# A change to a kernel

A Trainium2 kernel in raw Bass. Each change is traced through the code before it is run; then its result is given, and at the end why.

## The inputs

From the reference program:

~~~python
D_MODEL = 1024
BATCH = 1
SEQ = 512
DEPTH = 2
PLE_DIM = 256
EPS = 1e-6
BLOCK = 128
SB_HEADS = 8
SB_DIM = 64
SB_WIDTH = SB_HEADS * SB_DIM
HG_HEADS = 4
HG_DK = 128
HG_DV = 128
HG_QK = HG_HEADS * HG_DK
HG_V = HG_HEADS * HG_DV
HG_CHUNK = 64
AB_SPLITS = [SB_WIDTH] * 3 + [HG_QK] * 2 + [HG_V] * 2
AB_IN = sum(AB_SPLITS)
AB_OUT = SB_WIDTH + HG_V
SW_HEADS = 16
SW_KV_HEADS = 4
SW_DIM = 64
SW_GROUP = SW_HEADS // SW_KV_HEADS
WINDOW = 128
C_IN = (SW_HEADS + 2 * SW_KV_HEADS) * SW_DIM
C_OUT = SW_HEADS * SW_DIM
N_BUCKETS = 32
MAX_DISTANCE = 128
D_FF = 2816
CONV_W = 3
N_EVEN = (DEPTH + 1) // 2
N_ODD = DEPTH // 2
DEPTH_2 = 1
CHUNK = 64
Q_BLOCK = 128
DIFF_HEADS = 8
DIFF_DH = 64
DIFF_W = DIFF_HEADS * 2 * DIFF_DH
CH_HEADS = 8
CH_DH = 64
CH_W = CH_HEADS * CH_DH
CH_LEFT = 8
REL_CLIP = 128
PEER_HEADS = 8
PEER_NKEYS = 128
PEER_NEXP = PEER_NKEYS * PEER_NKEYS
PEER_DKEY = 128
PEER_TOPK = 16
PEER_BLOCK = 128
IN_COLS = sum(IN_SIZES)
_drawn_inputs = setup_inputs
def setup_inputs(seed=0):
    out = dict(first_inputs(seed))
    for name, value in second_inputs(seed + 1).items():
        if name != "x":
            out[name + "_2"] = value
    return out
def setup_inputs(seed=0):
    import zlib
    import numpy as np
    out = dict(_drawn_inputs(seed))
    spreads = {}
    factors = {'mix_norm': 3.307,
     'hg_out_norm': 5.742,
     'q_norm': 8.0,
     'k_norm': 8.0,
     'sinks': 8.0,
     'ffn_norm': 3.113,
     'ffn_conv_b': 3.078,
     'ple_norm': 8.0,
     'norm1_w_2': 6.333,
     'b_gate_2': 8.0,
     'diff_lq1_2': 8.0,
     'diff_lk1_2': 5.402,
     'diff_lq2_2': 4.599,
     'diff_lk2_2': 3.41,
     'diff_subln_w_2': 8.0,
     'chunk_rel_bias_2': 8.0,
     'norm2_w_2': 8.0,
     'peer_wq_2': 6.434,
     'peer_keys_2': 6.447,
     'peer_u_2': 7.09,
     'peer_v_2': 6.433,
     'final_norm_w_2': 2.782}
    for name, (base, spread) in spreads.items():
        noise = np.random.default_rng([zlib.crc32(name.encode()), seed]).standard_normal(out[name].shape)
        drawn = base * np.exp(spread * noise) if base else spread * noise
        out[name] = __import__('jax').numpy.asarray(drawn.astype(out[name].dtype))
    for name, factor in factors.items():
        out[name] = (out[name] * factor).astype(out[name].dtype)
    return out
~~~

## The kernel

This version passes the check below. Parts that the changes do not touch are left out, as marked.

~~~python
import math
from contextlib import ExitStack, contextmanager
import numpy as np
import concourse.bass as bass
import concourse.mybir as mybir
F32 = mybir.dt.float32
F32R = mybir.dt.float32r
U32 = mybir.dt.uint32
I32 = mybir.dt.int32
ACT = mybir.ActivationFunctionType
ALU = mybir.AluOpType
AX = mybir.AxisListType
P = 128
TOKENS = 512
BLOCKS = TOKENS // P
D_MODEL = 1024
D_TILES = D_MODEL // P
EPS = 1e-6
RING = 2
UNROLL = 4
SLOT_TILES = 16
SLOT = SLOT_TILES * P
SB_HEADS, SB_DIM = 8, 64
HG_HEADS = 4
SW_HEADS, SW_KV = 16, 4
BUCKETS, WINDOW, MAX_DISTANCE = 32, 128, 128
FF_TILES = 2816 // P
CONV = 3
PLE_TILES = 2
# ... lines 30 to 39 stand in the diff
                    distance=TOKENS, level_masks=8 * P, slopes=DIFF_HEADS, eps=1,
                    bucket_rows=2 * WINDOW + P - 1)
COLUMN_WIDTHS = dict(mix0=8, mix1=8, ffn0=8, ffn1=8, ple0=8, ple1=8, norm1=8, norm2=8, final=8,
                     hg_norm=1, q_norm=1, k_norm=1, subln=1, lb=HG_HEADS, b_gate=16,
                     conv0=3 * 44, conv1=3 * 44, conv_b0=44, conv_b1=44,
                     sinks=SW_HEADS, lambdas=4 * 64, rel_bias=SW_HEADS)
def offsets(widths):
    at, out = 0, {}
# ... lines 48 to 51 left out
CONST_AT, CONST_N = offsets(CONST_WIDTHS)
COLUMN_AT, COLUMN_N = offsets(COLUMN_WIDTHS)
# ... lines 54 to 84 left out
    def __init__(self, tensor=None, vector=None, scalar=None, meet=True):
        self.tensor, self.vector, self.scalar, self.meet = tensor, vector, scalar, meet
class Split:
    def __init__(self, memory, tiles):
        self.memory, self.tiles = memory, tiles
    def high(self, n):
        return cut(self.memory, n * TOKENS, TOKENS)
    def low(self, n):
        return cut(self.memory, n * TOKENS + self.tiles * TOKENS, TOKENS)
    def __call__(self, n):
        return self.high(n), self.low(n)
def cut(ap, start, size):
    return ap[:, bass.ds(start, size)]
def after(signals):
    return signals + 1
def over_slots(eng, first, count, step):
    rounds = count // UNROLL if count >= 2 * UNROLL else 0
# ... lines 102 to 107 left out
def split_product(k, out, left, right, start, stop):
    for n, (a, b) in enumerate(((0, 0), (1, 0), (0, 1))):
        last = k.nc.tensor.matmul(out, left[a], right[b], start=start and n == 0, stop=stop and n == 2,
                                  skip_group_check=True)
        if n == 0:
            begun = last
    return begun, last
class Core:
    def __init__(self, nc, ctx, dram):
        self.nc, self.ctx, self.dram = nc, ctx, dram
# ... lines 118 to 120 left out
        self.ring = ctx.enter_context(nc.sbuf_tensor("weights_split", [P, RING * 2 * SLOT], F32R))
        self.consts = self.sbuf("constants", [P, CONST_N])
        self.columns = self.sbuf("columns", [P, COLUMN_N])
        self.banks = ctx.enter_context(nc.psum_tensor("banks", [P, 8, 512], F32))
        self.raw_in = [self.sem(f"weights_raw_in_{i}") for i in range(RING)]
        self.high_made = self.sem("weights_high_made")
# ... lines 127 to 131 left out
        self.slots = 0
        self.scopes, self.named = [], 0
    def sbuf(self, name, shape):
        return self.ctx.enter_context(self.nc.sbuf_tensor(name, shape, F32))
# ... lines 136 to 141 left out
    def take(self, columns, dtype=F32):
        self.named += 1
        name = f"memory_{self.named}"
        return self.scopes[-1].enter_context(self.nc.sbuf_tensor(name, [P, columns], dtype))[:, :]
    def take_split(self, tiles):
        return Split(self.take(2 * tiles * TOKENS, F32R), tiles)
    def sem(self, name):
        if self.period is None:
            return self.ctx.enter_context(self.nc.semaphore(name))
        self.period_sems.append(self.period.enter_context(self.nc.semaphore(name)))
        return self.period_sems[-1]
    def sem_from_one(self, name):
        self.from_one.append(self.sem(name))
        return self.from_one[-1]
    def plan(self, periods):
        stages, before = [], []
# ... lines 158 to 166 left out
        for period, _ in before:
# ... lines 168 to 172 left out
        def tensor(pe):
            for sem in cleared:
                pe.sem_clear(sem)
            for sem in from_one:
                pe.sem_inc(sem, 1)
        return tensor
    def const(self, name):
        at, width = CONST_AT[name]
        return self.consts[:, at:at + width]
    def column(self, name, index=None):
        at, width = COLUMN_AT[name]
# ... lines 184 to 186 left out
    def tile(self, place, n):
        at = place * 2 * SLOT + n * P
        return self.ring[:, at:at + P], self.ring[:, at + SLOT:at + SLOT + P]
    def hold(self, eng):
        eng.sem_inc(self.held, 1)
    def take_slots(self, count):
        first = self.slots
        self.slots += count
        return first
    def slot_begins(self, pe, place, turn):
        pe.wait_ge(self.weights_ready[place], turn + 1)
    def release_previous(self, matmul, place):
        matmul.then_inc(self.weights_used[(place - 1) % RING], 1)
def projection(k, name, n_tiles, ktiles, source, evacuate, engine="scalar", banks=(0, 1, 2, 3), meet=False):
    slots = n_tiles * ktiles // SLOT_TILES
    per_slot = SLOT_TILES // ktiles
    first = k.take_slots(slots)
# ... lines 204 to 220 left out
        def step(j, slot, place, turn):
            for n in range(per_slot):
                tile = slot * per_slot + n
                eng.wait_ge(bank_filled, tile + 1)
                evacuate(eng, k.banks[:, banks[(j * per_slot + n) % nb], :], tile).then_inc(bank_free, 1)
        over_slots(eng, first, slots, step)
    return Stage(tensor=tensor, meet=meet, **{engine: reader})
def token_projection(k, name, slots, source, out, width, meet=False):
    first = k.take_slots(slots)
    filled, free = k.sem(name + "_banks_filled"), k.sem(name + "_banks_free")
# ... lines 231 to 247 left out
        rows = out.rearrange("p (b n) -> p b n", b=BLOCKS)
        def step(j, slot, place, turn):
            act.wait_ge(filled, slot + 1)
            k.nc.scalar.activation(rows[:, :, bass.ds(slot * 256, 256)], both[j % 2][:, :, :],
                                   ACT.Copy).then_inc(free, 1)
# ... lines 253 to 256 left out
def copy_into(k, memory, scale=1.0):
    def evacuate(act, bank, tile):
        return k.nc.scalar.activation(cut(memory, tile * TOKENS, TOKENS), bank, ACT.Copy, scale=scale)
    return evacuate
def add_to_residual(k):
    def evacuate(dve, bank, tile):
        h = cut(k.h, tile * TOKENS, TOKENS)
        return k.nc.vector.tensor_tensor(h, bank, h, ALU.add)
    return evacuate
def norm(k, name, gain, out):
# ... lines 267 to 269 left out
    squared, summed, totalled, rooted, ready, scaled, high_made = (
        k.sem(f"{name}_{s}") for s in ("squared", "summed", "totalled", "rooted", "ready", "scaled", "high_made"))
# ... lines 272 to 301 left out
    def tensor(pe):
        pe.wait_ge(summed, D_TILES - 1)
        k.nc.tensor.matmul(k.banks[:, 0, :], k.const("ones"), total, start=True, stop=True).then_inc(totalled, 1)
    return Stage(tensor=tensor, vector=vector, scalar=scalar)
def split_stage(k, name, source, tiles, out):
    high_made = k.sem(name + "_high_made")
    def scalar(act):
        for n in range(tiles):
            k.nc.scalar.activation(out.high(n), cut(source, n * 512, 512), ACT.Copy).then_inc(high_made, 1)
    def vector(dve):
        for n in range(tiles):
# ... lines 313 to 318 stand in the diff
    stages = [norm(k, name + "_norm", name, hn)]
    act_in = k.take_split(FF_TILES)
    gate, up = k.take(2 * 512), k.take(2 * 512)
    filled, free = k.sem(name + "_pair_filled"), k.sem(name + "_pair_free")
    conv_done, silu_done, multiplied, high_made, low_made, dve_order = (k.sem(f"{name}_{s}") for s in (
        "conv_done", "silu_done", "multiplied", "high_made", "low_made", "vector_order"))
    first = k.take_slots(FF_TILES)
    taps, bias = f"conv{layer}", f"conv_b{layer}"
    def tensor(pe):
        def step(j, slot, place, turn):
            k.slot_begins(pe, place, turn)
            pe.wait_ge(free, slot + 1)
            for n in range(2):
                for kk in range(D_TILES):
                    begun, mm = split_product(k, k.banks[:, 2 * (j % 2) + n, :], k.tile(place, n * D_TILES + kk),
# ... lines 334 to 338 left out
    def vector(dve):
        dve.sem_inc(free, 2)
        def step(j, slot, place, turn):
# ... lines 342 to 363 left out
            half = slice(p * 512, (p + 1) * 512)
            k.nc.vector.tensor_tensor(up[:, half], gate[:, half], up[:, half], ALU.mult).then_inc(multiplied, 1)
            dve.wait_ge(high_made, slot + 1)
            k.nc.vector.tensor_tensor(act_in.low(slot), up[:, half], act_in.high(slot).bitcast(F32),
                                      ALU.subtract).then_inc(low_made, 1)
            dve.wait_ge(low_made, slot + 1)
        over_slots(dve, first, FF_TILES, step)
    def scalar(act):
        def step(j, slot, place, turn):
            p = j % 2
            act.wait_ge(conv_done, slot + 1)
            half = slice(p * 512, (p + 1) * 512)
            k.nc.scalar.activation(gate[:, half], gate[:, half], ACT.Silu).then_inc(silu_done, 1)
            act.wait_ge(multiplied, slot + 1)
# ... lines 378 to 408 stand in the diff
            add_to_residual(k)(dve, k.banks[:, n, :], n)
    return stages + [up_stage, Stage(tensor=down_tensor, vector=down_vector)]
def layer_embedding(k, layer):
    name = f"ple{layer}"
    hn = k.take_split(D_TILES)
    embedding, gates, product = k.take(PLE_TILES * 512), k.take(D_TILES * 512), k.take(512)
    embedding_split = k.take_split(PLE_TILES)
    loaded, order = k.sem(name + "_embedding_in"), k.sem(name + "_product_order")
    def load(act):
        act.dma_start(embedding.rearrange("p (c t) -> p c t", c=PLE_TILES), k.dram["p"][layer]).then_inc(loaded, 16)
    def gate(act, bank, tile):
# ... lines 420 to 430 left out
    gated = projection(k, name + "_gate", D_TILES, D_TILES, hn, gate, meet=True)
    mixed = projection(k, name + "_mix", D_TILES, PLE_TILES, embedding_split, add, engine="vector", meet=True)
    return [loading, normed, split_stage(k, name + "_embedding", embedding, PLE_TILES, embedding_split), gated, mixed]
def turn(k, name, source, width, tiles, finish, engine="scalar"):
    filled, free = k.sem(name + "_turned"), k.sem(name + "_turn_free")
    def tensor(pe):
        for n, tile in enumerate(tiles):
            if n >= 4:
                pe.wait_ge(free, n - 3)
            for b in range(BLOCKS):
                mm = k.nc.tensor.transpose(k.banks[:, n % 4, b * P:(b + 1) * P],
                                           source[:, b * width + tile * P:b * width + (tile + 1) * P],
                                           k.const("ident"))
            mm.then_inc(filled, 1)
# ... lines 445 to 449 left out
def turn_split(k, name, source, width, tiles, out, scale=1.0, gain=None, gate=None):
    filled, high_made, low_made, scaled = (k.sem(f"{name}_{s}") for s in ("turned", "high_made", "low_made", "scaled"))
    gated = k.take(len(tiles) * 512) if gate is not None else None
    def tensor(pe):
        for n, tile in enumerate(tiles):
            if n >= 4:
                pe.wait_ge(low_made, n - 3)
            for b in range(BLOCKS):
                mm = k.nc.tensor.transpose(k.banks[:, n % 4, b * P:(b + 1) * P],
                                           source[:, b * width + tile * P:b * width + (tile + 1) * P],
                                           k.const("ident"))
            mm.then_inc(filled, 1)
# ... lines 462 to 489 left out
    at = [0, 512, 896, 1152]
# ... lines 491 to 495 left out
    (staged, scored, absolute, exped, logged, summed, raw_sum, exponent_ready, weights_done, attended, emptied) = (
        (k.sem_from_one if s in ("scored", "emptied") else k.sem)("stick_" + s) for s in ("staged", "scored", "absolute", "exp_neg", "log1p", "softplus", "softplus_raw",
                                      "exponent", "weights", "attended", "emptied"))
    pairs = SB_HEADS // 2
# ... lines 500 to 570 left out
    activated, order, floors = k.sem("hgrn_activated"), k.sem("hgrn_gates_order"), k.sem("hgrn_lower_bound")
# ... lines 572 to 605 left out
    halves = [64, 32, 16, 8, 4, 2, 1]
# ... lines 607 to 613 left out
     state_ready, attended, emptied, end_order, q_dec, k_dec) = (
# ... lines 615 to 710 left out
        mm = k.nc.tensor.matmul
# ... lines 712 to 752 left out
    def vector(dve):
        v = k.nc.vector
        dve.wait_ge(rooted, 1)
        v.tensor_reduce(sums, temp.rearrange("p (c n) -> p c n", n=width), AX.X, ALU.add).then_inc(order, 1)
        dve.wait_ge(rooted, 2)
        v.reciprocal(rstd, deviation).then_inc(order, 1)
        dve.wait_ge(order, 2)
        v.scalar_tensor_tensor(out=v3, in0=v3, scalar=scale, in1=rstd.unsqueeze(2).broadcast_to([P, count, width]),
                               op0=ALU.mult, op1=ALU.mult)
# ... lines 762 to 787 left out
        stages.append(Stage(scalar=gather))
# ... lines 789 to 798 left out
    count = len(units)
# ... lines 800 to 804 left out
    turned = [k.take(span) for _ in range(2)]
# ... lines 806 to 965 left out
    spread_done, made, copied, written = (k.sem("window_bias_" + s) for s in ("spread", "made", "copied", "written"))
    def vector(dve):
        v = k.nc.vector
        v.tensor_copy(spread[0:BUCKETS + 1, :].rearrange("p (h n) -> p h n", h=SW_HEADS),
                      k.column("rel_bias")[0:BUCKETS + 1, :].unsqueeze(2).broadcast_to([BUCKETS + 1, SW_HEADS, P])
                      ).then_inc(spread_done, 1)
        for h in range(SW_HEADS):
            dve.wait_ge(made, h + 1)
            if h >= 2:
                dve.wait_ge(written, 16 * (h - 1))
            v.tensor_copy(row[h % 2], k.banks[:, h % 2, 0:pitch]).then_inc(copied, 1)
    def tensor(pe):
        pe.wait_ge(spread_done, 1)
        for h in range(SW_HEADS):
            if h >= 2:
                pe.wait_ge(copied, h - 1)
            k.nc.tensor.matmul(k.banks[:, h % 2, 0:pitch], spread[0:BUCKETS + 1, h * P:(h + 1) * P],
                               k.const("bucket_rows")[0:BUCKETS + 1, :], start=True, stop=True).then_inc(made, 1)
# ... lines 984 to 994 left out
    rows = k.take(CH_HEADS * pitch)
    loaded, built, written = (k.sem("chunk_bias_" + s) for s in ("loaded", "built", "written"))
# ... lines 997 to 999 left out
    def vector(dve):
        dve.wait_ge(loaded, 16)
        k.nc.vector.tensor_copy(rows3[:, :, 0:flat], table3[:, :, 0:1].broadcast_to([P, CH_HEADS, flat])).then_inc(built, 1)
        k.nc.vector.tensor_copy(rows3[:, :, flat:pitch], table3[:, :, 0:pitch - flat]).then_inc(built, 1)
# ... lines 1004 to 1017 left out
        hn = k.take_split(D_TILES)
        stages = [norm(k, "mix1_norm", "mix1", hn),
                  projection(k, "c_heads", 10, D_TILES, hn, copy_into(k, heads)),
                  token_projection(k, "c_values", 1, hn, values, 256, meet=True)]
# ... lines 1022 to 1072 left out
    units, which = [], []
    for tile in range(2):
        for half in range(2):
# ... lines 1076 to 1081 left out
    def load(dve, i):
        if dve is None:
            return 2
        return [k.nc.vector.tensor_copy(q_heads, cut(heads, i * 1024, 1024)),
                k.nc.vector.tensor_copy(k_head, cut(key_pairs, i * 512, 512))]
# ... lines 1087 to 1104 left out
def branches(k):
# ... lines 1106 to 1110 left out
        hn = k.take_split(D_TILES)
        stages = [norm(k, "norm1", "norm1", hn),
                  projection(k, "in_heads", 24, D_TILES, hn, copy_into(k, heads)),
                  token_projection(k, "in_values", 6, hn, values, 1536, meet=True)]
# ... lines 1115 to 1120 left out
    made, exped = k.sem("lambda_made"), k.sem("lambda_exped")
# ... lines 1122 to 1137 left out
    stages.append(Stage(vector=lambda_vector, scalar=lambda_scalar))
    units = []
    for n in range(BLOCKS):
        for half in range(2):
# ... lines 1142 to 1172 left out
    stages.append(Stage(vector=table_vector, scalar=table_scalar))
    units_c, which = [], []
    for half in range(2):
# ... lines 1176 to 1195 left out
    operand = k.take_split(D_TILES)
    norm_again = norm(k, "norm1_again", "norm1", operand)
    gates, product = k.take(2 * 4096), k.take(512)
# ... lines 1199 to 1205 left out
    def second(dve, bank, tile):
# ... lines 1207 to 1211 left out
        k.nc.vector.tensor_tensor(m, product, m, ALU.add).then_inc(order, 1)
        return dve.drain()
    chunk_operand = Split(operand.memory, 4)
    stages += [norm_again,
               projection(k, "gate_d", 8, 8, operand, gate(0)),
               projection(k, "gate_c", 8, 8, operand, gate(8), banks=(4, 5, 6, 7), meet=True),
               split_stage(k, "branch_d_operand", mixed_d, 8, operand),
               projection(k, "branch_d", 8, 8, operand, first, engine="vector", meet=True),
               split_stage(k, "branch_c_operand", mixed_c, 4, chunk_operand),
               projection(k, "branch_c", 8, 4, chunk_operand, second, engine="vector", meet=True),
# ... lines 1222 to 1228 stand in the diff
    best = k.take(lists * TOPK)
    index, index_f = k.take(lists * TOPK), k.take(lists * TOPK)
    sums = [k.take(PEER_HEADS * TOPK * TOPK) for _ in range(2)]
    picked = k.take(PEER_HEADS * TOPK)
    pick, row_col, row_col_f = k.take(P), k.take(2 * P), k.take(2 * P)
    match, product = k.take(2048), k.take(2048)
    chosen = k.take(3 * P)
    shifted, exped_s, total, inverse = k.take(P), k.take(P), k.take(8), k.take(8)
    (loaded, staged, scored, copied, order, exp_in, exp_out, ready, turned_up, emptied) = (
        (k.sem_from_one if s in ("scored", "chosen", "copied", "emptied", "turned") else k.sem)("route_" + s) for s in (
        "keys_in", "staged", "scored", "copied", "order", "to_exp", "exped", "chosen", "turned", "emptied"))
    best4 = best.rearrange("p (s h r) -> p h s r", h=PEER_HEADS, s=2)
    index4 = index_f.rearrange("p (s h r) -> p h s r", h=PEER_HEADS, s=2)
# ... lines 1242 to 1247 stand in the diff
            a.activation(q_block.rearrange("p (h t) -> p h t", h=D_TILES),
                         queries.rearrange("p (h t) -> p h t", h=D_TILES)[:, :, bass.ds(b * P, P)],
                         ACT.Copy).then_inc(staged, 1)
            act.wait_ge(scored, after(b + 1))
# ... lines 1252 to 1259 stand in the diff
                             ACT.Copy).then_inc(emptied, 1)
    def tensor(pe):
        pe.wait_ge(loaded, 16)
        with pe.Fori(0, BLOCKS) as b:
            pe.wait_ge(staged, b + 1)
            pe.wait_ge(copied, after(b * 4))
            for h in range(PEER_HEADS):
                for s in range(2):
                    rows = slice(64 * s, 64 * s + 64)
                    mm = k.nc.tensor.matmul(k.banks[:, 2 * s + h // 4, h % 4 * P:(h % 4 + 1) * P],
# ... lines 1270 to 1275 stand in the diff
                mm = k.nc.tensor.transpose(k.banks[:, 4, n * P:(n + 1) * P], chosen[:, n * P:(n + 1) * P],
                                           k.const("ident"))
            mm.then_inc(turned_up, 1)
    def vector(dve):
        v = k.nc.vector
        steps = 19
        with dve.Fori(0, BLOCKS) as b:
# ... lines 1283 to 1288 left out
            def ranked(count, width, values, spare, top, where):
                def of(memory, n, size):
                    return memory[:, n * size:(n + 1) * size]
                for n in range(count):
                    last = v.max(of(top, n, TOPK)[:, 0:8], of(values, n, width))
# ... lines 1294 to 1317 left out
            for s in range(2):
# ... lines 1319 to 1324 left out
                last = v.tensor_reduce(chosen[:, s * P:(s + 1) * P], product.rearrange("p (n c) -> p n c", c=TOPK),
# ... lines 1326 to 1329 left out
            v.tensor_tensor(shifted.rearrange("p (h r) -> p h r", h=PEER_HEADS), picked3,
                            picked3[:, :, 0:1].broadcast_to(by_head), ALU.subtract).then_inc(exp_in, 1)
            dve.wait_ge(exp_out, b + 1)
            exps = exped_s.rearrange("p (h r) -> p h r", h=PEER_HEADS)
            then(v.tensor_reduce(total, exps, AX.X, ALU.add))
            then(v.reciprocal(inverse, total))
            v.tensor_tensor(chosen[:, 2 * P:3 * P].rearrange("p (h r) -> p h r", h=PEER_HEADS), exps,
# ... lines 1337 to 1510 stand in the diff
def load_inputs(k):
    def scalar(act):
        act.dma_start(k.consts[:, :], k.dram["consts"]).then_inc(k.inputs_in, 16)
        act.dma_start(k.columns[:, :], k.dram["columns"]).then_inc(k.inputs_in, 16)
        act.dma_start(k.h[:, :], k.dram["x"]).then_inc(k.inputs_in, 16)
        act.wait_ge(k.inputs_in, 48)
    return Stage(scalar=scalar)
def store(k, source):
    stored = k.sem("stored")
# ... lines 1520 to 1523 left out
def program(nc, dram, stop=None):
# ... lines 1525 to 1536 left out
        stages = k.plan(periods)
# ... lines 1538 to 1550 left out
            def load(place, slot, turn):
                if turn is not None:
                    sp.wait_ge(k.weights_ready[place], turn)
                sp.dma_start(k.raw[:, place * SLOT:(place + 1) * SLOT],
                             dram["weights"][bass.ds(slot, 1)].rearrange("s p n -> (s p) n")
                             ).then_inc(k.raw_in[place], 16)
# ... lines 1557 to 1592 left out
def weight_stream(a):
# ... lines 1594 to 1604 left out
    tiles = [feature(parts[n], 8) for n in (0, 1, 3, 4, 6, 2, 5)]
# ... lines 1606 to 1610 left out
    tiles += [feature(c, 8), feature(a["c_w_out"][0], 8)] + layer_rest(1)
    qd, kd, vd, qc, kc, vc, gd, gc = np.split(w2, np.cumsum([1024] * 3 + [512] * 3 + [1024] * 2)[:-1], axis=1)
    tiles += [feature(w, 8) for w in (qd, kd, qc, kc, vd, vc, gd, gc)]
    tiles += [feature(a["w_branch_diff_2"][0], 8), feature(a["w_branch_chunk_2"][0], 4),
# ... lines 1615 to 1626 stand in the diff
    def down(v):
        return v.reshape(-1, P).T
    def rows(v):
# ... lines 1630 to 1645 left out
def host_arrays(a):
    keys = a["peer_keys_2"][0].transpose(1, 3, 0, 2).reshape(P, PEER_HEADS * PEER_KEYS)
    table = a["chunk_rel_bias_2"][0][:, ::-1].reshape(1, -1)
    return {"x": feature_major(a["x"][0], D_TILES), "consts": constants(), "columns": column_array(a),
            "weights": weight_stream(a), "peer_keys": np.ascontiguousarray(keys),
            "p": np.stack([feature_major(a["p"][i, 0], PLE_TILES).reshape(P, PLE_TILES, TOKENS) for i in range(2)]),
            "chunk_table": np.ascontiguousarray(np.broadcast_to(table, (P, table.size)))}
def build(nc, shapes, stop=None):
    dram = {n: nc.dram_tensor(f"in_{n}", s, F32, kind="ExternalInput").ap() for n, s in shapes.items()}
# ... lines 1655 to 1660 stand in the diff
    import concourse.bacc as bacc
    from concourse.bass_utils import run_bass_kernel_spmd
    arrays = host_arrays({n: np.asarray(v) for n, v in inputs.items()})
# ... lines 1664 to 1668 left out
~~~

## The check

Each version is built for the chip and then run in the instruction-level simulator with its race detector on. The run must end, and the outputs must be finite and agree with the reference within bounds. A version can fail by a data race, a semaphore race, a deadlock, NaN or inf, wrong values, a read of memory that it has not written, or a refusal by the build. The simulator fills memory that was never written with NaN and refuses most reads of bytes that still belong to an earlier tile. The race detector takes semaphore waits and drains, with what follows from them, as order. Queue order serves between TensorE's matmuls and transposes, except in the row-tile case below; on another engine it does not order a compute instruction's write after an earlier compute instruction's read, whatever the distance. It also counts as data races, when nothing orders them, two engines on one PSUM bank and 32-partition quadrant, reads included; two matmuls from different row tiles of one tiling mode into one bank and quadrant; and two Pool instructions in which different Q7 cores both read or both write the same 16 partitions, the cores being counted from each operand's start partition. A wait on an engine's compute instruction covers its earlier compute instructions. Most reads of SBUF or PSUM bytes last written under another tensor's name are refused, padding included.

## Change 1, to the kernel above

~~~diff
--- before.py
+++ after.py
@@ -30,10 +30,12 @@
 DIFF_HEADS = 8
 CH_HEADS, REL_CLIP = 8, 128
 PEER_HEADS, PEER_KEYS, TOPK = 8, 128, 16
-GROUP = 4
+GROUP = 8
 GROUPS = PEER_KEYS // GROUP
 CHUNK_TOKENS = 64
 CHUNKS = TOKENS // CHUNK_TOKENS
+ROUTING_PAIRS = 3
+MATRIX_PAIRS = CHUNKS * 2
 LAM_INIT = 0.8 - 0.6 * math.exp(-0.3 * 0)
 NEG = -1e30
 CONST_WIDTHS = dict(ident=P, ones=P, neg_tri=P, neg_ones=P, neg_mask=P, strict=P, head_pair=P, iota=P,
@@ -313,6 +315,32 @@
             dve.wait_ge(high_made, n + 1)
             k.nc.vector.tensor_tensor(out.low(n), cut(source, n * 512, 512), out.high(n).bitcast(F32), ALU.subtract)
     return Stage(vector=vector, scalar=scalar)
+def collect(k, slots, operand, filled, ready=None, used=None):
+    first = k.take_slots(slots)
+    def tensor(pe):
+        def step(position, slot, place, turn, begins=False, ends=False):
+            k.slot_begins(pe, place, turn)
+            for kk in range(2):
+                if ready:
+                    ready(pe, slot, kk)
+                for n in range(D_TILES):
+                    begun, last = split_product(k, k.banks[:, n, :], k.tile(place, kk * D_TILES + n),
+                                                operand(slot, kk, position), kk == 0 and begins, kk == 1 and ends)
+                    if kk == 0 and n == 0:
+                        k.release_previous(begun, place)
+                    if kk == 1 and ends:
+                        last.then_inc(filled, 1)
+                if used and not (kk == 1 and ends):
+                    last.then_inc(used, 1)
+        step(0, 0, first % RING, first // RING, begins=True)
+        rounds = (slots - 2) // UNROLL
+        with pe.Fori(0, rounds) as r:
+            for j in range(UNROLL):
+                g = first + 1 + j
+                step((1 + j) % UNROLL, r * UNROLL + (1 + j), g % RING, r * (UNROLL // RING) + g // RING)
+        for s in range(1 + rounds * UNROLL, slots):
+            step(s % UNROLL, s, (first + s) % RING, (first + s) // RING, ends=s == slots - 1)
+    return tensor
 def feed_forward(k, layer):
     name = f"ffn{layer}"
     hn = k.take_split(D_TILES)
@@ -378,31 +406,8 @@
             k.nc.scalar.activation(act_in.high(slot), up[:, half], ACT.Copy).then_inc(high_made, 1)
         over_slots(act, first, FF_TILES, step)
     up_stage = Stage(tensor=tensor, vector=vector, scalar=scalar)
-    down_first = k.take_slots(FF_TILES // 2)
     down_filled = k.sem(name + "_down_filled")
-    def down_tensor(pe):
-        def step(j, slot, place, turn, last=False):
-            k.slot_begins(pe, place, turn)
-            for kk in range(2):
-                for n in range(D_TILES):
-                    begun, mm = split_product(k, k.banks[:, n, :], k.tile(place, kk * D_TILES + n),
-                                              act_in(slot * 2 + kk), kk == 0 and first_slot, kk == 1 and last)
-                    if kk == 0 and n == 0:
-                        k.release_previous(begun, place)
-                    if kk == 1 and last:
-                        mm.then_inc(down_filled, 1)
-        count = FF_TILES // 2
-        first_slot = True
-        step(0, 0, down_first % RING, down_first // RING)
-        first_slot = False
-        rounds = (count - 2) // UNROLL
-        with pe.Fori(0, rounds) as r:
-            for j in range(UNROLL):
-                g = down_first + 1 + j
-                step(j, r * UNROLL + (1 + j), g % RING, r * (UNROLL // RING) + g // RING)
-        for s in range(1 + rounds * UNROLL, count):
-            g = down_first + s
-            step(0, s, g % RING, g // RING, last=s == count - 1)
+    down_tensor = collect(k, FF_TILES // 2, lambda slot, kk, at: act_in(slot * 2 + kk), down_filled)
     def down_vector(dve):
         for n in range(D_TILES):
             dve.wait_ge(down_filled, n + 1)
@@ -1222,7 +1227,8 @@
                split_stage(k, "out_operand", merged, 8, operand),
                projection(k, "out", 8, 8, operand, add_to_residual(k), engine="vector", meet=True)]
     return stages
-def routing(k, queries, key_table, turned):
+def routing(k, queries, key_table, turned, units):
+    pairs = ROUTING_PAIRS
     lists = 2 * PEER_HEADS
     q_block = k.take(D_TILES * P)
     scores = [k.take(lists * P), k.take(lists * P)]
@@ -1242,6 +1248,7 @@
     quad = [P, PEER_HEADS, TOPK, TOPK]
     def scalar(act):
         a = k.nc.scalar
+        units.start(act)
         act.dma_start(key_table, k.dram["peer_keys"]).then_inc(loaded, 16)
         with act.Fori(0, BLOCKS) as b:
             act.wait_ge(scored, after(b))
@@ -1252,8 +1259,13 @@
             act.wait_ge(ready, after(b))
             for n in range(4):
                 a.activation(scores[0][:, n * 512:(n + 1) * 512], k.banks[:, n, :], ACT.Copy).then_inc(copied, 1)
+            with act.Fori(0, pairs - 1) as pair:
+                for q in range(RING):
+                    units.activate(act, b * pairs + pair, q)
             act.wait_ge(exp_in, b + 1)
             a.activation(exped_s, shifted, ACT.Exp).then_inc(exp_out, 1)
+            for q in range(RING):
+                units.activate(act, b * pairs + (pairs - 1), q)
             act.wait_ge(turned_up, after(b + 1))
             for n in range(3):
                 a.activation(cut(turned, b * P + n * 512, P), k.banks[:, 4, n * P:(n + 1) * P],
@@ -1270,6 +1282,9 @@
                                             q_block[rows, h * P:(h + 1) * P], key_table[rows, h * P:(h + 1) * P],
                                             start=True, stop=True)
             mm.then_inc(scored, 1)
+            with pe.Fori(0, pairs) as pair:
+                for q in range(RING):
+                    units.product(pe, b * pairs + pair, q)
             pe.wait_ge(ready, after(b + 1))
             pe.wait_ge(emptied, after(b * 3))
             for n in range(3):
@@ -1337,174 +1352,185 @@
                             inverse.unsqueeze(2).broadcast_to(by_head), ALU.mult).then_inc(ready, 1)
             assert done[0] == steps, done[0]
     return Stage(tensor, vector, scalar)
-def routing_matrix(k, turned):
+def routing_matrix(k, turned, units):
     batch = 4
-    rows = [k.take(batch * P) for _ in range(2)]
-    cols = [k.take(batch * P) for _ in range(2)]
+    depth = 4
+    rows = [k.take(batch * P) for _ in range(depth)]
+    cols = [k.take(batch * P) for _ in range(depth)]
     staging = k.take(P * CHUNK_TOKENS)
     (rows_ready, cols_ready, made, emptied, stored) = (
         (k.sem_from_one if s in ("made", "stored") else k.sem)("matrix_" + s) for s in (
         "rows", "columns", "made", "emptied", "stored"))
     per_chunk = CHUNK_TOKENS // batch
+    halves = per_chunk // (RING * depth)
     choice_i, choice_j, weight = (turned[:, n * 512:(n + 1) * 512] for n in range(3))
     three = [P, batch, P]
-    def batches(eng, body):
-        with eng.Fori(0, CHUNKS) as chunk:
-            with eng.Fori(0, per_chunk // 2) as pair:
-                for p in range(2):
-                    body(chunk * per_chunk + pair * 2, p)
+    before = BLOCKS * ROUTING_PAIRS
     def vector(dve):
-        dve.sem_inc(made, 1)
-        def body(base, p):
-            dve.wait_ge(made, after(base + p))
-            for t in range(batch):
-                at = base * batch + (p * batch + t)
-                last = k.nc.vector.tensor_scalar(rows[p][:, t * P:(t + 1) * P], k.const("iota"), cut(choice_i, at, 1),
-                                                 cut(weight, at, 1), ALU.is_equal, ALU.mult)
-            last.then_inc(rows_ready, 1)
-            k.nc.vector.tensor_tensor(cols[p].rearrange("p (t n) -> p t n", t=batch),
-                                      k.const("iota").unsqueeze(1).broadcast_to(three),
-                                      cut(choice_j, base * batch + p * batch, batch).unsqueeze(2).broadcast_to(three),
-                                      ALU.is_equal).then_inc(cols_ready, 1)
-        batches(dve, body)
+        dve.sem_inc(made, depth - 1)
+        with dve.Fori(0, CHUNKS * per_chunk // depth) as four:
+            for p in range(depth):
+                base = four * depth + p
+                dve.wait_ge(made, after(base))
+                for t in range(batch):
+                    at = four * (depth * batch) + (p * batch + t)
+                    last = k.nc.vector.tensor_scalar(rows[p][:, t * P:(t + 1) * P], k.const("iota"),
+                                                     cut(choice_i, at, 1), cut(weight, at, 1), ALU.is_equal, ALU.mult)
+                last.then_inc(rows_ready, 1)
+                k.nc.vector.tensor_tensor(cols[p].rearrange("p (t n) -> p t n", t=batch),
+                                          k.const("iota").unsqueeze(1).broadcast_to(three),
+                                          cut(choice_j, four * (depth * batch) + p * batch, batch).unsqueeze(
+                                              2).broadcast_to(three), ALU.is_equal).then_inc(cols_ready, 1)
     def tensor(pe):
-        def body(base, p):
-            pe.wait_ge(rows_ready, base + (p + 1))
-            pe.wait_ge(cols_ready, base + (p + 1))
-            pe.wait_ge(emptied, base + (p + 1))
-            for t in range(batch):
-                s = slice(t * P, (t + 1) * P)
-                mm = k.nc.tensor.matmul(k.banks[:, p, s], rows[p][:, s], cols[p][:, s], start=True, stop=True)
-            mm.then_inc(made, 1)
-        batches(pe, body)
+        with pe.Fori(0, CHUNKS * halves) as pair:
+            for q in range(RING):
+                units.product(pe, pair + before, q)
+                for p in range(depth):
+                    base = pair * (RING * depth) + (q * depth + p)
+                    pe.wait_ge(rows_ready, base + 1)
+                    pe.wait_ge(cols_ready, base + 1)
+                    pe.wait_ge(emptied, base + 1)
+                    for t in range(batch):
+                        s = slice(t * P, (t + 1) * P)
+                        mm = k.nc.tensor.matmul(k.banks[:, p, s], rows[p][:, s], cols[p][:, s], start=True, stop=True)
+                    mm.then_inc(made, 1)
     def scalar(act):
-        act.sem_inc(emptied, 2)
+        act.sem_inc(emptied, depth)
         by_token = staging.rearrange("p (j t) -> p t j", t=CHUNK_TOKENS)
         with act.Fori(0, CHUNKS) as chunk:
-            act.wait_ge(stored, after(chunk * 16))
-            with act.Fori(0, per_chunk // 2) as pair:
-                for p in range(2):
-                    act.wait_ge(made, after(chunk * per_chunk + pair * 2 + (p + 2)))
-                    k.nc.scalar.activation(by_token[:, bass.ds(pair * 2 * batch + p * batch, batch), :],
-                                           k.banks[:, p, :].rearrange("p (t n) -> p t n", t=batch),
-                                           ACT.Copy).then_inc(emptied, 1)
-            act.wait_ge(emptied, chunk * per_chunk + (per_chunk + 2))
+            with act.Fori(0, halves) as half:
+                for q in range(RING):
+                    units.activate(act, chunk * halves + half + before, q)
+                    act.wait_ge(stored, after(chunk * 16))
+                    for p in range(depth):
+                        base = half * (RING * depth) + (q * depth + p)
+                        act.wait_ge(made, after(chunk * per_chunk + base + depth))
+                        k.nc.scalar.activation(by_token[:, bass.ds(half * (RING * depth * batch)
+                                                                   + (q * depth + p) * batch, batch), :],
+                                               k.banks[:, p, :].rearrange("p (t n) -> p t n", t=batch),
+                                               ACT.Copy).then_inc(emptied, 1)
+            act.wait_ge(emptied, chunk * per_chunk + (per_chunk + depth))
             act.dma_start(k.dram["routing"][bass.ds(chunk, 1)].rearrange("c p j t -> (c p) (j t)"),
                           staging).then_inc(stored, 16)
         act.wait_ge(stored, after(CHUNKS * 16))
     return Stage(tensor, vector, scalar)
-def experts(k, hn):
-    hidden = [k.take_split(GROUP) for _ in range(2)]
-    gates = [k.take(GROUP * 512) for _ in range(2)]
-    activated, gated = k.take(2 * 512), k.take(2 * 512)
-    per_group = GROUP * D_TILES // SLOT_TILES
-    u_tiles, v_tiles = SLOT_TILES // D_TILES, SLOT_TILES // GROUP
-    assert per_group == RING
-    first = k.take_slots(GROUPS * 2 * per_group)
-    (filled, free, gelu_done, multiplied, high_made, ready, gates_in, out_filled, out_free) = (
-        (k.sem_from_one if s in ("ready", "out_filled") else k.sem)("experts_" + s) for s in (
-            "filled", "free", "gelu_done", "multiplied", "high_made", "ready", "gates_in", "out_filled", "out_free"))
-    def in_groups(eng, hide, give):
-        hide(0, 0, 0)
-        with eng.Fori(0, GROUPS // 2 - 1) as r:
+class HiddenUnits:
+    def __init__(self, k, hn, buffers):
+        self.k, self.hn, self.buffers = k, hn, buffers
+        self.first = k.take_slots(PEER_KEYS // 2)
+        self.filled, self.activated = k.sem("hidden_filled"), k.sem("hidden_activated")
+        self.written = [k.sem_from_one(f"hidden_written_{q}") for q in range(RING)]
+    def product(self, pe, pair, q):
+        k = self.k
+        place = (self.first + q) % RING
+        k.slot_begins(pe, place, pair + (self.first + q) // RING)
+        for n in range(2):
+            pe.wait_ge(self.activated, pair * 4 + (2 * q + n + 1))
+            for kk in range(D_TILES):
+                begun, last = split_product(k, k.banks[:, 6 + n, :], k.tile(place, n * D_TILES + kk), self.hn(kk),
+                                            kk == 0, kk == D_TILES - 1)
+                if n == 0 and kk == 0:
+                    k.release_previous(begun, place)
+            last.then_inc(self.filled, 1)
+    def start(self, act):
+        act.sem_inc(self.activated, 2)
+    def activate(self, act, pair, q):
+        k = self.k
+        act.wait_ge(self.written[q], after(pair * 16))
+        for n in range(2):
+            act.wait_ge(self.filled, pair * 4 + (2 * q + n + 1))
+            k.nc.scalar.activation(self.buffers[q][:, n * TOKENS:(n + 1) * TOKENS], k.banks[:, 6 + n, :],
+                                   ACT.Gelu).then_inc(self.activated, 1)
+        act.wait_ge(self.activated, pair * 4 + (2 * q + 4))
+        act.dma_start(k.dram["hidden"][bass.ds(pair * RING + q, 1)].rearrange("s p n -> (s p) n"),
+                      self.buffers[q]).then_inc(self.written[q], 16)
+def experts(k, units):
+    gates = [k.take(GROUP * TOKENS) for _ in range(2)]
+    loaded = [k.take(GROUP * TOKENS) for _ in range(2)]
+    gated = k.take(2 * TOKENS)
+    operand = k.take_split(4)
+    before, pairs = BLOCKS * ROUTING_PAIRS + MATRIX_PAIRS, PEER_KEYS // 4
+    (group_in, multiplied, high_made, ready, used, out_filled) = (
+        (k.sem_from_one if s in ("ready", "used") else k.sem)("experts_" + s) for s in (
+            "group_in", "multiplied", "high_made", "ready", "used", "out_filled"))
+    group_in = [group_in, k.sem("experts_group_in_1")]
+    collected = collect(k, PEER_KEYS // 2, lambda slot, kk, at: operand((2 * at + kk) % 4), out_filled,
+                        ready=lambda pe, slot, kk: pe.wait_ge(ready, after(slot * 2 + (kk + 1))), used=used)
+    def tensor(pe):
+        with pe.Fori(before, pairs) as pair:
+            for q in range(RING):
+                units.product(pe, pair, q)
+        for n in range(2):
+            pe.wait_ge(units.activated, 2 * 2 * pairs + (n + 1))
+        collected(pe)
+    def vector(dve):
+        v = k.nc.vector
+        def low(p, e, tile):
+            dve.wait_ge(high_made, tile + 1)
+            v.tensor_tensor(operand.low(e % 4), gated[:, e % 2 * 512:e % 2 * 512 + 512],
+                            operand.high(e % 4).bitcast(F32), ALU.subtract).then_inc(ready, 1)
+            dve.wait_ge(ready, after(tile + 1))
+        with dve.Fori(0, GROUPS // 2) as r:
             for p in range(2):
-                hide(r * 2 + (p + 1), 1 - p, r * 4 + (2 * p + 1))
-                give(r * 2 + p, p, r * 4 + (2 * p + 2))
-        hide(GROUPS - 1, 1, 2 * GROUPS - 3)
-        give(GROUPS - 2, 0, 2 * GROUPS - 2)
-        give(GROUPS - 1, 1, 2 * GROUPS - 1)
-    def tensor(pe):
-        def slots(turn, body):
-            for q in range(per_group):
-                place = (first + q) % RING
-                k.slot_begins(pe, place, turn + (first + q) // RING)
-                body(q, place)
-        def hide(g, p, turn):
-            def body(q, place):
-                for n in range(u_tiles):
-                    tile = u_tiles * q + n
-                    pe.wait_ge(free, g * GROUP + (tile + 1))
-                    for kk in range(D_TILES):
-                        begun, last = split_product(k, k.banks[:, tile, :], k.tile(place, n * D_TILES + kk), hn(kk),
-                                                    kk == 0, kk == D_TILES - 1)
-                        if n == 0 and kk == 0:
-                            k.release_previous(begun, place)
-                    last.then_inc(filled, 1)
-            slots(turn, body)
-        def give(g, p, turn):
-            pe.wait_ge(ready, after(g * GROUP + GROUP))
-            def body(q, place):
-                for n in range(v_tiles):
-                    pe.wait_ge(out_free, g * D_TILES + (v_tiles * q + n + 1))
-                    for e in range(GROUP):
-                        begun, last = split_product(k, k.banks[:, 4 + n, :], k.tile(place, n * GROUP + e),
-                                                    hidden[p](e), e == 0, e == GROUP - 1)
-                        if n == 0 and e == 0:
-                            k.release_previous(begun, place)
-                    last.then_inc(out_filled, 1)
-            slots(turn, body)
-        in_groups(pe, hide, give)
+                dve.wait_ge(group_in[p], r * 32 + 32)
+                gate = gates[p].rearrange("p (c j t) -> p c j t", c=CHUNKS, j=GROUP)
+                for e in range(GROUP + 1):
+                    tile = r * (2 * GROUP) + (p * GROUP + e)
+                    if e < GROUP:
+                        v.tensor_tensor(gated[:, e % 2 * 512:e % 2 * 512 + 512].rearrange("p (c t) -> p c t", c=CHUNKS),
+                                        loaded[p][:, e * 512:(e + 1) * 512].rearrange("p (c t) -> p c t", c=CHUNKS),
+                                        gate[:, :, e, :], ALU.mult).then_inc(multiplied, 1)
+                    if e >= 1:
+                        low(p, e - 1, r * (2 * GROUP) + (p * GROUP + e - 1))
+        for n in range(D_TILES):
+            dve.wait_ge(out_filled, n + 1)
+            add_to_residual(k)(dve, k.banks[:, n, :], n)
     def scalar(act):
-        def hide(g, p, turn):
-            early = isinstance(g, int) and g == 0
-            if not early:
-                act.wait_ge(ready, after(g * GROUP - GROUP))
+        def load(p, group):
             act.dma_start(gates[p].rearrange("p (c n) -> p c n", c=CHUNKS),
                           k.dram["routing"].rearrange("c p j t -> p c (j t)")[
-                              :, :, bass.ds(g * (GROUP * CHUNK_TOKENS), GROUP * CHUNK_TOKENS)]).then_inc(gates_in, 16)
-            for e in range(GROUP + 1):
-                if e < GROUP:
-                    act.wait_ge(filled, g * GROUP + (e + 1))
-                    if not (early and e < 2):
-                        act.wait_ge(multiplied, g * GROUP + (e - 1))
-                    k.nc.scalar.activation(activated[:, e % 2 * 512:e % 2 * 512 + 512], k.banks[:, e, :],
-                                           ACT.Gelu).then_inc(gelu_done, 1)
-                if e >= 1:
-                    f = e - 1
-                    act.wait_ge(multiplied, g * GROUP + (f + 1))
-                    k.nc.scalar.activation(hidden[p].high(f), gated[:, f % 2 * 512:f % 2 * 512 + 512],
+                              :, :, bass.ds(group * (GROUP * CHUNK_TOKENS), GROUP * CHUNK_TOKENS)]
+                          ).then_inc(group_in[p], 16)
+            act.dma_start(loaded[p].rearrange("p (s n) -> p s n", s=GROUP // 2),
+                          k.dram["hidden"].rearrange("s p n -> p s n")[:, bass.ds(group * (GROUP // 2), GROUP // 2), :]
+                          ).then_inc(group_in[p], 16)
+        def groups(r, more):
+            for p in range(2):
+                for e in range(GROUP):
+                    tile = r * (2 * GROUP) + (p * GROUP + e)
+                    act.wait_ge(multiplied, tile + 1)
+                    act.wait_ge(used, after(tile))
+                    k.nc.scalar.activation(operand.high(e % 4), gated[:, e % 2 * 512:e % 2 * 512 + 512],
                                            ACT.Copy).then_inc(high_made, 1)
-        in_groups(act, hide, lambda g, p, turn: None)
-    def vector(dve):
-        v = k.nc.vector
-        dve.sem_inc(free, GROUP)
-        dve.sem_inc(out_free, 4)
-        def hide(g, p, turn):
-            dve.wait_ge(gates_in, g * 16 + 16)
-            gate = gates[p].rearrange("p (c j t) -> p c j t", c=CHUNKS, j=GROUP)
-            if not (isinstance(g, int) and g == 0):
-                dve.wait_ge(out_filled, after(g * D_TILES - D_TILES))
-            for e in range(GROUP + 1):
-                if e < GROUP:
-                    half = slice(e % 2 * 512, e % 2 * 512 + 512)
-                    dve.wait_ge(gelu_done, g * GROUP + (e + 1))
-                    dve.sem_inc(free, 1)
-                    v.tensor_tensor(gated[:, half].rearrange("p (c t) -> p c t", c=CHUNKS),
-                                    activated[:, half].rearrange("p (c t) -> p c t", c=CHUNKS),
-                                    gate[:, :, e, :], ALU.mult).then_inc(multiplied, 1)
-                if e >= 1:
-                    f = e - 1
-                    dve.wait_ge(high_made, g * GROUP + (f + 1))
-                    v.tensor_tensor(hidden[p].low(f), gated[:, f % 2 * 512:f % 2 * 512 + 512],
-                                    hidden[p].high(f).bitcast(F32), ALU.subtract).then_inc(ready, 1)
-                    dve.wait_ge(ready, after(g * GROUP + (f + 1)))
-        def give(g, p, turn):
-            for n in range(D_TILES):
-                dve.wait_ge(out_filled, after(g * D_TILES + (n + 1)))
-                add_to_residual(k)(dve, k.banks[:, 4 + n % 4, :], n).then_inc(out_free, 1)
-        in_groups(dve, hide, give)
+                if more:
+                    load(p, r * 2 + (p + 2))
+        act.sem_inc(used, 4)
+        for q in range(RING):
+            act.wait_ge(units.written[q], after(before * 16))
+        load(0, 0)
+        load(1, 1)
+        with act.Fori(before, pairs) as pair:
+            for q in range(RING):
+                units.activate(act, pair, q)
+        for q in range(RING):
+            act.wait_ge(units.written[q], after(pairs * 16))
+        with act.Fori(0, GROUPS // 2 - 1) as r:
+            groups(r, True)
+        groups(GROUPS // 2 - 1, False)
     return Stage(tensor, vector, scalar)
 def expert_layer(k):
     hn = k.take_split(D_TILES)
-    stages = [norm(k, "norm2", "norm2", hn)]
+    buffers = [k.take(2 * TOKENS) for _ in range(RING)]
     with k.scope():
         turned = k.take(3 * 512)
         with k.scope():
             queries, key_table = k.take(8 * 512), k.take(8 * P)
-            stages += [projection(k, "peer_queries", 8, 8, hn, copy_into(k, queries), meet=True),
-                       routing(k, queries, key_table, turned)]
-        stages.append(routing_matrix(k, turned))
-    return stages + [experts(k, hn)]
+            stages = [norm(k, "norm2", "norm2", hn),
+                      projection(k, "peer_queries", 8, 8, hn, copy_into(k, queries), meet=True)]
+            units = HiddenUnits(k, hn, buffers)
+            stages.append(routing(k, queries, key_table, turned, units))
+        stages.append(routing_matrix(k, turned, units))
+    return stages + [experts(k, units)]
 def last_norm(k):
     out = k.take(8 * 512)
     return [norm(k, "final_norm", "final", out), store(k, out)]
@@ -1615,12 +1641,7 @@
               feature(a["w_out_2"][0], 8), feature(a["peer_wq_2"][0], 8)]
     u = a["peer_u_2"][0].reshape(P, P, D_TILES, P).transpose(1, 2, 3, 0)
     v = a["peer_v_2"][0].reshape(P, P, D_TILES, P).transpose(1, 2, 0, 3)
-    u_groups = u.reshape(GROUPS, GROUP * D_TILES, P, P)
-    v_groups = v.reshape(GROUPS, GROUP, D_TILES, P, P).transpose(0, 2, 1, 3, 4).reshape(GROUPS, -1, P, P)
-    tiles += [u_groups[0]]
-    for g in range(1, GROUPS):
-        tiles += [u_groups[g], v_groups[g - 1]]
-    tiles += [v_groups[GROUPS - 1]]
+    tiles += [u.reshape(-1, P, P), v.reshape(-1, P, P)]
     stream = np.concatenate(tiles)
     return np.ascontiguousarray(stream.reshape(-1, SLOT_TILES, P, P).transpose(0, 2, 1, 3)).reshape(-1, P, SLOT)
 def column_array(a):
@@ -1655,6 +1676,7 @@
     dram["out"] = nc.dram_tensor("out_0", (P, D_TILES * TOKENS), F32, kind="ExternalOutput").ap()
     dram["window_rows"] = nc.dram_tensor("window_rows", (SW_HEADS, P, CONST_WIDTHS["bucket_rows"]), F32).ap()
     dram["chunk_rows"] = nc.dram_tensor("chunk_rows", (CH_HEADS, P, TOKENS + P - 1), F32).ap()
+    dram["hidden"] = nc.dram_tensor("hidden", (PEER_KEYS // 2, P, 2 * TOKENS), F32).ap()
     dram["routing"] = nc.dram_tensor("routing", (CHUNKS, P, PEER_KEYS, CHUNK_TOKENS), F32).ap()
     program(nc, dram, stop)
 def kernel(**inputs):
~~~

### Trace

1. The diff in its order.
   - Constants: `GROUP = 8` makes `GROUPS` 16; `ROUTING_PAIRS = 3`, `MATRIX_PAIRS = 16`.
   - `collect`: a shared accumulation over banks 0-7, with optional `ready` and `used` semaphores.
   - `feed_forward`: its down product goes through `collect`.
   - `routing`: `units.start`, `units.product` and `units.activate` are added, on banks 6-7.
   - `routing_matrix`: depth 4, banks 0-3, with hidden products between.
   - `HiddenUnits`: `filled`, `activated`, `written[q]`, two buffers, DRAM `hidden`.
   - `experts`: `gates`, `loaded`, `gated`, a 4-tile `operand`, and new semaphores.
   - `expert_layer`, weight order, and the `hidden` DRAM tensor.

2. Weight slots. Hidden units take 128/2 = 64 and the collection 64; the old code took 16 more groups of 4 tiles, 32*2*2 = 128. The stream is all of `u` (1024 tiles, 64 slots), then all of `v`. In `product`, slot = first + 2*pair + q, and the turn is `pair + (self.first + q) // RING`, which is that slot over 2. In `collect`, `kk * D_TILES + n` names expert 2*slot+kk and feature n, matching `v`'s order. These agree.

3. `collect` for the feed-forward: 11 slots, rounds = 9//4 = 2. Slot 0, then 1-8, then 9 and 10. `start` is set only at slot 0, kk 0; `filled` is raised per bank at slot 10, kk 1, as before. For the experts: 64 slots, rounds 15, slots 1-60, then 61-63. The position is slot%4 in each form, so `operand((2 * at + kk) % 4)` is expert%4.

4. Hidden products. Does bank 6 get overwritten early? `activated` starts at 2. Pair 0: q=0 needs 1 and 2; q=1, n=0 needs 3, reached only by the first Gelu. Middle pair 14, q=0, n=0 needs 57, which is 2 plus 55 Gelus, so the last bank-6 Gelu of pair 13 (number 55) is done. Closed by `pe.wait_ge(self.activated, pair * 4 + (2 * q + n + 1))`. The buffer is guarded by `act.wait_ge(self.written[q], after(pair * 16))`: 1 for pair 0, 17 for pair 1, hence a complete previous write. Before the write, `activated` must be pair*4+2q+4, which is exactly 2 plus all Gelus so far.

5. Pair counts. Routing gives 4*3 = 12; the matrix gives 8 chunks * 2 halves = 16, numbered from 12; the experts run 28 to 31. Total 32. On ScalarE, block b activates pairs 0 and 1, then the `exp`, then pair 2. TensorE may stop in pair 2's second slot until those Gelus run. The `exp` needs only VectorE, fed by scores already copied, so no cycle appears.

6. Matrix depth. `made` starts at 1 and gains 3: 4. VectorE waits `after(base)`; base 4 needs 5, hence one finished batch before `rows[0]` is rewritten. ScalarE waits base+5, which is 4 plus base+1 batches. `emptied` starts at 4 without the extra one; base 4 needs 5. All are right for four buffers. Staging is guarded by `stored` before the first copy of each chunk.

7. Expert loads. `group_in[p]` gains 16 from each of two DMAs, and VectorE waits for the full 32 per round; the Trainium skill's DMA page says only the full count means landed. The next load into `p` follows all eight `multiplied` waits of that group, so neither buffer is overwritten early and no later increment can fill the count. Group g reads hidden slots 4g to 4g+3, units 8g to 8g+7, matching `e * 512`. The first loads need slots 0-7, covered by `after(before * 16)` = 449. Later loads follow the wait for 513.

8. Banks at the collection: TensorE waits `activated` 129 and 130; 2 + 128 = 130, so banks 6 and 7 are read out before `collected(pe)`.

9. `operand` has four tiles, reused at tile+4. Writer: `act.wait_ge(used, after(tile))` then `operand.high(e % 4)`. Reader: the 24 matmuls of one expert, whose last does `last.then_inc(used, 1)`. What does `used` start at? It is in `("ready", "used")`, so it is a `sem_from_one`, and the plan's `pe.sem_inc(sem, 1)` makes it 1. Then `act.sem_inc(used, 4)` makes it 5.
   - Tile 0 waits 1, tile 3 waits 4; both pass properly.
   - Tile 4 waits `after(4)` = 5, and 5 is there with no expert consumed. It writes `operand.high(0)`, which expert 0's matmuls read.
   - Middle tile 20 waits 21, hence 16 uses, experts 0-15; the tile held in that place is expert 16, which needs a seventeenth.
   The matrix's `made`, also from one, gains `depth - 1`; this one gains the full depth.

10. Does anything else order tile 4's write after expert 0's reads? ScalarE also waits `multiplied` 5, which comes from VectorE. VectorE's multiply of tile 4 follows `low` of tile 2, which waits `high_made` and its own `ready`; apart from the plan's `pe.sem_inc(sem, 1)` that starts `ready` at one, none is raised by TensorE. Inside the loop VectorE has no wait on TensorE; `out_filled` comes only after it. The loads wait on nothing from TensorE here either. The weight splitter's lines are left out, and the printed ScalarE and VectorE expert code does not wait on it. `operand.low(0)` for tile 4 follows `high_made` 5, so it inherits the same gap. Nothing printed orders these writes after the reads of the same SBUF bytes.

11. Is it met in practice? The write can start after four rounds of small 512-column work, while TensorE has 24 matmuls per expert and waits also on weight slots. With the detector the order is what counts, and every tile from 4 on lacks it.

12. Other expert accesses. `gated[e%2]` is rewritten after `low` of e-2, which waited for `high_made`; ordered. `ready` needs slot*2+kk+2, which is 1 plus that tile's lows; right. The last matmul excludes `used` and carries `filled` instead, so no double increment.

13. Space, in bytes per partition: constants 2952*4 = 11808, columns 736*4 = 2944, `h` 16384, ring 32768, raw 16384 if it has two slots; experts' scope `hn` 32768, buffers 8192, gates 32768, `loaded` 32768, `gated` 4096, `operand` 16384. The sum is 207264 against about 208 KiB usable. The experts' scope fits with about 5.6 KiB left, apart from unprinted small allocations.

14. Weighing: counts, banks, DRAM traffic and slots close. The one fault is the credit of `used`, one too many because the semaphore already begins at one. It lets ScalarE overwrite an operand tile that TensorE may still be reading, with no order between them. Wrong values could follow too, but the unordered access should be reported first, so a data race is forecast.

Verdict before the run: it fails with a data race (chance of passing: 4 in 100).

### Result

The version failed with a data race.

~~~text
RaceCondition: Single-core race (core 0)
WRITE(memory_183) without proper synchronization with prior op READ(memory_183) which is PE instruction #12382, but this WRITE is only synchronized with PE instructions through #12359.
Prior Instruction I-7647 :  PE Matmult out=[dt.float32@banks_set+3584:[[4096, 128], [1, 512]]] in=[dt.float32r@memory_183_set:[[4096, 128], [1, 512]], dt.float32r@weights_split_set+2944:[[8192, 128], [1, 128]]] start_tensor_calc=False stop_tensor_calc=False tile_size=(128, 128) tile_position=(0, 0) 
Current Instruction I-13983 : ACT Activation wait:S[experts_used]>=R[Activation_tmp_13979] out=[dt.float32r@memory_183_set:[[4096, 128], [1, 512]]] in=[dt.float32@memory_182_set:[[1024, 128], [1, 512]], 0, 1, 0] func=ActivationFunctionType.Copy  update:S[experts_high_made]++1
~~~

## Trying a fix

Step 9 found this. `memory_183` is `operand`; `experts_used` is `used`. The prior read fits the 23rd matmul of an expert's 24, in bank 7, with `operand.high(0)`. The ScalarE `Copy` is covered only through #12359, 23 numbers earlier. The repair must remove the surplus credit.

~~~diff
--- before.py
+++ after.py
@@ -1505,5 +1505,5 @@
                 if more:
                     load(p, r * 2 + (p + 2))
-        act.sem_inc(used, 4)
+        act.sem_inc(used, 3)
         for q in range(RING):
             act.wait_ge(units.written[q], after(before * 16))
~~~

`used` now begins at 1 + 3 = 4. Tile 3 passes on 4, and tile 4 needs 5, hence expert 0 consumed. Tile 127 needs 128, hence 124 uses, of the 127 that `collect` raises, so the stricter wait causes no deadlock. VectorE's `low` follows `high_made` and inherits the order. No space or bank changes. The remaining risk is a second fault that the first hid, in the later loads or the final reads. Chance of passing: 88 in 100.

The patched version passed the check.

The pass confirms that `used` carried one credit too many, and that no second fault stood behind it in the simulator; the patched version was not run on a chip. The patch cures the fault: reuse now waits for the release of the expert that held the tile. It gives up only the overlap that was unsafe and keeps the whole change. No other printed start shows the same slip.

## Why change 1 failed

The deciding rule, from the code, is that where the writer of tile n waits for n + 1, as `act.wait_ge(used, after(tile))` does, the starting credit must not exceed the number of free buffers, the helper's one included. Before the change, `dve.wait_ge(out_filled, after(g * D_TILES - D_TILES))` held back the multiplies, and so ScalarE's copies, until the group that last used `hidden[p]` was consumed. The Trainium skill's overview calls the engines unsynchronized, so a chip could overwrite an operand mid-read.

The trace in hindsight. Step 9 decided it, and step 10 showed that no other semaphore brings order from TensorE; both hold. The pass of the patched version settles, for the simulator, the closed checks on slots, banks, the `hidden` DRAM traffic, `made`, `emptied` and the space, though not the exact sum. Step 9 relied on the plan, whose lines are partly left out; the printed `pe.sem_inc(sem, 1)` supports it, and so does the run. Step 13 assumed the size of the raw buffer and left out small allocations.

To carry over. When a change adds a free-buffer semaphore that is both started at one by a helper and topped up by hand, add the two starts and check that the wait for the first reuse cannot pass before one release.
